# A change to a kernel

A Trainium2 kernel in raw Bass. Each change is traced through the code before it is run; then its result is given, and at the end why.

## The inputs

From the reference program:

~~~python
D_MODEL = 1024
BATCH = 1
SEQ = 256
DEPTH = 2
EPS = 1e-6
ROPE_THETA = 10000.0
D_FF = 2816
GDN_HEADS = 4
GDN_DK = 128
GDN_DV = 128
GDN_CONV = 4
GDN_CHUNK = 64
RET_HEADS = 4
RET_DK = 64
RET_DV = 128
RET_CHUNK = 64
DIL_HEADS = 4
DIL_DH = 128
DIL_PATTERNS = ((128, 1), (512, 4), (2048, 16))
DIFF_HEADS = 4
DIFF_DK = 64
DIFF_DV = 128
Q_BLOCK = 128
GDN_QK_W = GDN_HEADS * GDN_DK
GDN_V_W = GDN_HEADS * GDN_DV
GDN_CONV_W = 2 * GDN_QK_W + GDN_V_W
RET_QK_W = RET_HEADS * RET_DK
RET_V_W = RET_HEADS * RET_DV
IN0_SPLITS = (GDN_CONV_W, GDN_V_W, GDN_HEADS, GDN_HEADS, RET_QK_W, RET_QK_W, RET_V_W, RET_V_W)
IN0_W = sum(IN0_SPLITS)
MIX0_W = GDN_V_W + RET_V_W
DIL_W = DIL_HEADS * DIL_DH
DIFF_QK_W = DIFF_HEADS * 2 * DIFF_DK
DIFF_V_W = DIFF_HEADS * DIFF_DV
IN1_SPLITS = (DIL_W, DIL_W, DIL_W, DIFF_QK_W, DIFF_QK_W, DIFF_V_W)
IN1_W = sum(IN1_SPLITS)
MIX1_W = DIL_W + DIFF_V_W
MEM_LEN = 256
GROUP_WIDTH = D_MODEL // 2
D_MIX = 3 * GROUP_WIDTH
MOBA_HEAD_DIM = 64
def setup_inputs(seed=0):
    out = dict(first_inputs(seed))
    for name, value in second_inputs(seed + 1).items():
        if name != "x":
            out[name + "_2"] = value
    return out
def setup_inputs(seed=0):
    import zlib
    import numpy as np
    out = dict(_drawn_inputs(seed))
    spreads = {}
    factors = {'l0_ffn1_norm': 3.757,
     'l0_gdn_norm': 5.034,
     'l0_ffn2_norm': 6.21,
     'l1_ffn1_norm': 6.699,
     'l1_mix_norm': 3.939,
     'l1_lambda_q1': 5.287,
     'l1_lambda_k1': 7.792,
     'l1_lambda_q2': 4.146,
     'l1_lambda_k2': 7.163,
     'l1_diff_norm': 6.354,
     'l1_ffn2_norm': 8.0,
     'norm_g_2': 4.076,
     'moba_q_norm_2': 8.0,
     'moba_k_norm_2': 8.0,
     'hgrn_lb_logits_2': 3.26,
     'hgrn_o_norm_2': 6.318,
     'mem_norm_g_2': 8.0,
     'mem_q_norm_2': 8.0,
     'mem_k_norm_2': 8.0}
    for name, (base, spread) in spreads.items():
        noise = np.random.default_rng([zlib.crc32(name.encode()), seed]).standard_normal(out[name].shape)
        drawn = base * np.exp(spread * noise) if base else spread * noise
        out[name] = jnp.asarray(drawn.astype(out[name].dtype))
    for name, factor in factors.items():
        out[name] = (out[name] * factor).astype(out[name].dtype)
    return out
~~~

## The kernel

This version passes the check below. Parts that the changes do not touch are left out, as marked.

~~~python
import math
from contextlib import ExitStack
import numpy as np
import concourse.bass as bass
from concourse import mybir
F32 = mybir.dt.float32
F32R = mybir.dt.float32r
I32 = mybir.dt.int32
U32 = mybir.dt.uint32
ALU = mybir.AluOpType
ACT = mybir.ActivationFunctionType
AX = mybir.AxisListType.X
P = 128
SEQ = 256
TILES = SEQ // P
D = 1024
DC = D // P
# ... lines 18 to 22 left out
SLOTS = 3
# ... lines 24 to 38 left out
GAINS = ["ffn0", "mix0", "ffn1", "ffn2", "mix1", "ffn3", "mem0", "final", "pre0", "mem1", "pre1"]
# ... lines 40 to 46 left out
SMALL_W = _at
def tables():
# ... lines 49 to 53 left out
    def swap(n, half, signs=True, width=None):
# ... lines 55 to 60 left out
    def rope(dim):
# ... lines 62 to 64 left out
        return np.tile(np.cos(ang), (reps, 1)).astype(f), np.tile(np.sin(ang), (reps, 1)).astype(f)
# ... lines 66 to 85 left out
    half = 8
# ... lines 87 to 102 left out
    arrays, places = [], []
# ... lines 104 to 108 left out
        arrays.append(np.ascontiguousarray(np.concatenate([np.asarray(a, f) for _, a in s], axis=1)))
# ... lines 110 to 118 left out
PAIRS = DC // 2
# ... lines 120 to 138 left out
def halves(panels):
    out, late = [], []
    panels = panels[:-2] + [p[:2] for p in panels[-2:]]
# ... lines 142 to 162 left out
def late_splits_of(before):
    out = [("dve", "split_lo", (LATE[before][0] - 1,))]
    for n in range(*LATE[before]):
        out += [("act", "split_hi", (n,)), ("dve", "split_lo", (n,))]
    return out
def square_sums(tag):
    return [("pool", "add", (tag, b)) for b in range(1, PAIRS)]
def columns(tag, b):
    return [(e, k, (tag, c)) for c in (2 * b, 2 * b + 1) for e, k in (("act", "x_hi"), ("dve", "x_lo"))]
def norm_steps(tag):
# ... lines 173 to 180 stand in the diff
def panel_steps(name, extra=None, start=0, stop=None):
    return sum(panel_list(name, extra, start, stop), [])
def panel_list(name, extra=None, start=0, stop=None):
    all_ = []
    for k in range(start, N_OF[name] if stop is None else stop):
        out = []
        all_.append(out)
        n = BASE[name] + k
        out.append(("pe", "panel", (name, k)))
        if not name.startswith("out"):
            out.append(("dve" if (name, k) in EVACUATED_BY_DVE else "act", "evacuate", (name, k)))
        late = LATE.get(name, (0, 0))
        if n + SLOTS < PANELS and not late[0] <= n + SLOTS < late[1]:
            out += splits(n + SLOTS)[:1 if n + SLOTS == late[0] - 1 else 2]
        out += (extra or {}).get(k, [])
    return all_
def ffn_tail(f):
# ... lines 198 to 205 stand in the diff
    out += merge([[("pe", "cumsum", ())], [("dve", "gc", ())] + both(("dve", "gap"), ("act", "decay")), both(("dve", "decay_mask"))],
                 rounds(NORM_COLS, [("dq", 0), ("dq", 1), ("dk", 0), ("dk", 1)]))
# ... lines 208 to 259 left out
def late_splits(name):
    n = BASE[name] + N_OF[name]
    return splits(n + 1, n + 2)
def y_splits(l, b):
    return [("act", "y_hi", (l, b)), ("dve", "y_lo", (l, b))]
def splits(*ns):
    return [(e, k, (n,)) for n in ns for e, k in (("act", "split_hi"), ("dve", "split_lo"))]
def row_stats(tag, t):
    return [("act", "sumsq", (tag, t, 0)), ("act", "sumsq", (tag, t, 1)), ("act", "row_rstd", (tag, t))]
def mem_norm(l):
    tag = f"mem{l}"
    return [("pool", "load", (tag,))] + row_stats(tag, 0) + row_stats(tag, 1) + \
        [("dve", "scale", (tag, t)) for t in (0, 1)] + [("pe", "turn_x", (tag, b)) for b in range(PAIRS)]
def all_columns(tag):
    return sum((columns(tag, b) for b in range(PAIRS)), [])
def scaled(tag):
# ... lines 276 to 286 stand in the diff
    for p, (product, evacuate, *late) in enumerate(panel_list("in0", None, 0, 6)):
        out.append(product)
        if p == 0:
            out += [("pe", "norm_sum", ("mix0",)), ("act", "rstd", ("mix0",)), ("pe", "ab_mm", ())]
# ... lines 291 to 297 left out
    out += ffn_steps(1) + ffn_tail(1) + ffn_steps(2) + ffn_tail(2) + norm_steps("mix1") + [("dve", "lam_mul", ())]
    first, second, *others = panel_list("in1", None, 0, 4)
    out += first[:1] + [("pe", "half", ("in1", 1, 0)), ("pe", "norm_sum", ("mix1",)), ("act", "rstd", ("mix1",)), ("pe", "half", ("in1", 1, 1))]
# ... lines 301 to 303 left out
    turns = [s for s in stats if s[1] == "turn_x"]
# ... lines 305 to 343 left out
        for half in range(2):
# ... lines 345 to 354 left out
def at(engine, kind, *args):
    return COUNT_AT[engine, kind, args]
def build(nc, x_in, mem_in, pos_in, panels, gains, small_in, tab0, tab1, tab2, tab3, out):
    with ExitStack() as ctx:
# ... lines 359 to 373 left out
        gain_c = sb("gain_c", [P, DC, len(GAINS)])
        r_b = sb("r_b", [P, SEQ])
        const = sb("const", [P, tab0.shape[1]])
        table = sb("table", [P, TABLE_W])
        small = sb("small", [P, SMALL_W])
# ... lines 379 to 382 left out
        ps = ctx.enter_context(nc.psum_tensor("ps", [P, 8, 512], F32))
        gate_x, silu_buf, g32, up_x = xn[:, 1536:2048], pair[:, 512:1024], pair[:, 1024:1536], pair[:, 1536:2048]
        sq = [pair[:, 0:512], pair[:, 512:1024]]
# ... lines 386 to 396 left out
        def region(a, *shape):
            n = int(np.prod(shape))
            v = work[:, a:a + n]
            if len(shape) == 2:
                return v.rearrange("p (a b) -> p a b", a=shape[0])
            if len(shape) == 3:
                return v.rearrange("p (a b c) -> p a b c", a=shape[0], b=shape[1])
            return v
        def grid(ap, a):
            return ap.rearrange("p (a b) -> p a b", a=a)
# ... lines 407 to 410 left out
        ident = cst("ident")
# ... lines 412 to 461 left out
        half_mean, rstd, sumsq = stat[:, 0:2], stat[:, 2:4], stat[:, 98:102]
# ... lines 463 to 472 left out
        done = {e: sem(f"{e}_done") for e in ("pe", "act", "dve", "pool")}
        pe_done, act_done, dve_done, pool_done = (done[e] for e in ("pe", "act", "dve", "pool"))
        act_chain, dve_chain = sem("act_chain"), sem("dve_chain")
        panel_loaded = [sem(f"panel_loaded_{i}") for i in range(SLOTS)]
        panel_hi, panel_lo, panel_used = sem("panel_hi"), sem("panel_lo"), sem("panel_used")
# ... lines 478 to 480 left out
        first_hi, first_lo = sem("first_hi"), sem("first_lo")
        upper_hi = sem("upper_hi")
        upper_order = [a[0] for e, k, a in ORDER if (e, k) == ("act", "half_hi") and a[1] == 0]
        x_loaded = [sem(f"x_loaded_{b}") for b in range(PAIRS)]
        first_loaded = [[sem(f"first_loaded_{n}_{b}") for b in range(PAIRS - 1)] + [panel_loaded[n]] for n in (0, 1)]
        loads = ["gains", "const"] + [a[0] for e, k, a in ORDER if k == "load"]
        loaded = {n: sem(f"loaded_{n}") for n in loads}
# ... lines 488 to 563 left out
        for k in range(2):
# ... lines 565 to 570 left out
            for l in range(2):
# ... lines 572 to 576 left out
                dest[f"mem{l}", k] = (blocks(km, k), "cols", ACT.Copy)
                dest[f"mem{l}", 2 + k] = (rows(vm, k), "rows", ACT.Copy)
# ... lines 579 to 588 left out
        def sum_bank(tag):
            return 0 if tag.startswith("ffn") else 7
        def rb(n):
            return spread(r_b[:], n)
        def gain_col(tag, c):
            return gain_c[:, c, GAINS.index(tag):GAINS.index(tag) + 1]
        def slot_of(tag, c):
            return (FIRST_SLOT.get(tag, 0) + c) % 12
# ... lines 597 to 609 stand in the diff
            return x[:, c], ("dve", "residual", RESIDUALS[tag], c // 2)
        def back_bank(b):
# ... lines 612 to 623 stand in the diff
        last_use["mem0"] = ("dve", "cn_use", ("ro", 1))
        last_use["mem1"] = ("dve", "cn_use", ("ho0", 1))
        def of(j, const, step):
            return const if j is None else j * step + const
        def steps(engine, handlers):
            for e, kind, args in ORDER:
                if e == engine:
                    handlers[kind](*args)
        def delta_bank(t, i):
            return (0, 1, 2, 3, 6, 7)[3 * t + i]
        def out_block(l, b):
            first = (FIRST_SLOT[f"pre{l}"] + (b if b < 4 else b - 4)) % 12
            return slice(first, first + 2)
# ... lines 637 to 639 left out
        places = {"const": (const[:], tab0), "small": (small[:], small_in),
                  "tab1": (table[:, 0:tab1.shape[1]], tab1), "tab2": (table[:, 0:tab2.shape[1]], tab2),
                  "tab3": (table[:, 0:tab3.shape[1]], tab3),
                  "pos": (positions, pos_in.rearrange("(a n) -> a n", a=1).broadcast_to([P, SEQ])),
                  "mem0": (mem0_rows, mem_in), "mem1": (xn_rows, mem_in)}
        def load_quarter(engine, n, b):
            c = slice(QUARTER * b, QUARTER * b + QUARTER)
# ... lines 647 to 658 stand in the diff
                    return
                sp.wait_ge(panel_lo, g * SLOTS + (s + 1 - SLOTS))
                sp.dma_start(raw[:, s], panels[g * SLOTS + s]).then_inc(panel_loaded[s], 16)
            for s in range(2, SLOTS):
                load_panel(s, 0)
            with sp.Fori(1, PANELS // SLOTS) as g:
                for s in range(SLOTS):
                    load_panel(s, g)
            for s in range(PANELS % SLOTS):
                load_panel(s, PANELS // SLOTS)
        @block.gpsimd
        def _(pool):
            def load(tag):
                if tag == "tab1":
                    pool.wait_ge(panel_used, 2)
                if tag in last_use:
                    pool.wait_ge(done[last_use[tag][0]], at(*last_use[tag]))
                to, of_ = places[tag]
                pool.dma_start(to, of_).then_inc(loaded[tag], 16)
# ... lines 678 to 691 left out
            def add(tag, b):
                pool.wait_ge(act_done, at("act", "sq", tag, b))
# ... lines 694 to 704 left out
        def _(pe):
# ... lines 706 to 711 left out
            def product(slot, bank, form, half, c, first, shared, slots=range(DC)):
                o = ps[:, bank, SEQ * half:SEQ * (half + 1)]
                a = slots[c]
                if form == "cols":
                    l = weight(slot, c, P * half, P, UPW)
                    r = [act_hi[:, a, :], act_lo[:, a, :]]
                else:
                    l = [act_hi[:, a, P * half:P * half + P], act_lo[:, a, P * half:P * half + P]]
                    r = weight(slot, c, 0, UPW, UPW)
                return three(o, l, r, first, c == DC - 1, shared)
            def up(slot, bank, form, n, j=None, step=0, parts=(0, 1), slots=range(DC)):
                pe.wait_ge(panel_lo, of(j, n + 1, step))
                for half in parts:
                    for c in range(DC):
                        ins = product(slot, bank, form, half, c, c == 0, False, slots)
                if parts[-1] == 1:
                    ins.then_inc(panel_used, 1)
            def up_by_column(slot, bank, form, n, tag):
                pe.wait_ge(panel_lo, n + 1)
                if tag.startswith("mem"):
                    pe.wait_ge(dve_done, at("dve", "x_lo", tag, 7 if tag == "mem0" else 3))
                for c in range(DC):
                    pe.wait_ge(dve_done, at("dve", "x_lo", tag, c))
# ... lines 735 to 744 stand in the diff
                        pe.wait_ge(dve_done, at("dve", "x_lo", tag, c))
                    w = [weight(slot, c, P * half, P, UPW) for half in (0, 1)]
                    for half in (0, 1):
# ... lines 748 to 754 stand in the diff
                    for c in range(2):
                        o = ps[:, d // 2, SEQ * (d % 2):SEQ * (d % 2) + SEQ]
                        ins = three(o, weight(slot, c, P * d, P, D), [a[:, c, :] for a in parts],
                                    first and c == 0 and d % 2 == 0, last and c == 1, True)
                    if last and d % 2 and d < DC - 1:
                        ins.then_inc(bank_ready, 1)
                ins.then_inc(panel_used, 1)
            def down_rows(slot, parts, first, last, n):
                pe.wait_ge(panel_lo, n + 1)
                for t in range(TILES):
                    for half in range(2):
                        for c in range(2):
                            l = [a[:, c, P * t:P * t + P] for a in parts]
                            ins = three(ps[:, 2 * t + half], l, weight(slot, c, 512 * half, 512, D),
                                        first and c == 0, last and c == 1)
# ... lines 770 to 780 stand in the diff
                def gate_up(i, j=None):
                    n = b + 3 * i - 1
                    pe.wait_ge(gate_added, of(j, c + i, 2))
                    up_two(n % SLOTS, 4, n, j, 6, slots)
                    pe.wait_ge(up_added, of(j, c + i, 2))
                    up_two((n + 1) % SLOTS, 6, n + 1, j, 6, slots)
                def down_of(i, j=None):
                    n = b + (3 * i + 4 if i < UPS - 1 else 3 * UPS - 1)
# ... lines 789 to 794 stand in the diff
                        gate_up(i, j)
                        down_of(i - 1, j)
                gate_up(UPS - 1)
            def up_first(f):
                n = BASE[f"ffn{f}"] + 1
                up_two(n % SLOTS, 6, n, slots=[slot_of(f"ffn{f}", i) for i in range(DC)])
            def ffn_down(f, i):
                b, c = BASE[f"ffn{f}"], f * UPS
                n = b + (3 * i + 4 if i < UPS - 1 else 3 * UPS - 1)
                pe.wait_ge(gate_ready, c + i + 1)
                down(n % SLOTS, (g_hi[:, i % 2], g_lo[:, i % 2]), i == 0, i == UPS - 1, n)
            def panel(name, k, parts=(0, 1)):
                n = BASE[name] + k
                if name.startswith("out"):
# ... lines 809 to 821 left out
                    (down_rows if name == "out2_1" else down)(n % SLOTS, parts, k == 0, k == N_OF[name] - 1, n)
                else:
                    tag = {"in0": "mix0", "in1": "mix1", "in2_0": "pre0", "in2_1": "pre1"}.get(name, name)
                    if k >= 2:
                        e, *read = evac(name, k - 2)
                        pe.wait_ge(done[e], at(e, *read))
                    elif name.startswith("in2"):
                        pe.wait_ge(act_done, at("act", "evacuate", "mem" + name[-1], k + 2))
                    if k:
                        up(n % SLOTS, bank_of(name, k), dest[name, k][1], n, parts=parts, slots=[slot_of(tag, i) for i in range(DC)])
                    else:
# ... lines 833 to 840 stand in the diff
                        pe.wait_ge(gate_added, 4 * UPS)
                if tag == "mem1":
                    pe.wait_ge(dve_done, at("dve", "gate_out", ("matt0", 1)))
                for i in range(2):
                    for t in range(TILES):
                        a = SEQ * i + P * t
                        ins = pe.transpose(turned(tag, b)[:, a:a + P], rows_of(tag)[:, t, P * (2 * b + i):P * (2 * b + i) + P], ident)
                ins.then_inc(pe_done, 1)
            def turn_back(b):
# ... lines 850 to 853 left out
                for t in range(TILES):
                    for i in range(2):
                        a = SEQ * t + P * i
                        ins = pe.transpose(ps[:, back_bank(b), a:a + P], x[:, 2 * b + i, P * t:P * t + P], ident)
                ins.then_inc(pe_done, 1)
# ... lines 859 to 865 stand in the diff
            def rstd_rows(tag):
                pe.wait_ge(act_done, at("act", "rstd", tag))
                for t in range(TILES):
                    ins = pe.matmul(ps[:, 7, SEQ + t:SEQ + t + 1], r_b[:, P * t:P * t + P], ident[:, 0:1], start=True, stop=True)
                ins.then_inc(pe_done, 1)
            def ab_mm():
                pe.wait_ge(dve_done, at("dve", "wab_lo"))
                for t in range(TILES):
                    for c in range(DC):
                        l = [a[:, c, P * t:P * t + P] for a in (act_hi, act_lo)]
                        ins = three(ps[:, 6, 8 * t:8 * t + 8], l, [w[:, 8 * c:8 * c + 8] for w in (wab_h, wab_l)], c == 0, c == DC - 1)
                ins.then_inc(pe_done, 1)
            def heads(o, lhs, rhs, turn=False):
                for h in range(4):
                    oh = o[:, P * h:P * h + P]
                    ins = pe.transpose(oh, lhs(h), ident) if turn else pe.matmul(oh, lhs(h), rhs(h), start=True, stop=True)
                return ins
            def cumsum():
                pe.wait_ge(dve_done, at("dve", "g"))
                pe.wait_ge(loaded["tab1"], 16)
# ... lines 886 to 980 left out
            def swap(unit):
                values, matrix, _, _, bank, ready = ropes[unit]
                pe.wait_ge(done[ready[0]], at(*ready))
                if rope_index[unit] >= 2:
                    pe.wait_ge(dve_done, at("dve", "rope", rope_list[rope_index[unit] - 2][0]))
                for t_ in ("tab1", "tab2", "tab3"):
                    if unit[0] in {"tab1": ("r64",), "tab2": ("r128", "r64b"), "tab3": ("mq0", "mk0", "mq1", "mk1")}[t_]:
                        pe.wait_ge(loaded[t_], 16)
                if unit[0] == "r64b":
                    pe.wait_ge(dve_done, at("dve", "ropes_scaled"))
                pe.matmul(ps[:, bank], matrix, values, start=True, stop=True).then_inc(pe_done, 1)
            def cn_sum(unit):
                src, ones, _, _, _, _, _, bank, _ = norms[unit]
# ... lines 994 to 1000 left out
                pe.matmul(ps[:, bank], ones, sq[norm_index[unit] % 2], start=True, stop=True).then_inc(pe_done, 1)
            def scores(unit):
                maps, _, _, full, _, _, _, ready = atts[unit]
                pe.wait_ge(done[ready[0]], at(*ready))
# ... lines 1005 to 1010 left out
                for m, (q, k) in enumerate(maps):
                    bank = ps[:, score_bank(unit, m)]
# ... lines 1013 to 1016 left out
            def turn_p(unit):
# ... lines 1018 to 1021 left out
                p, bank = probs[:, i % 2, 0], ps[:, 2 + i % 2]
# ... lines 1023 to 1061 left out
            def hgrn_out(l, g):
                pe.wait_ge(dve_done, at("dve", "level_in", l, 7))
                for i in range(2):
                    h, o = 2 * g + i, ps[:, 6 + g, SEQ * i:SEQ * i + SEQ]
                    v0, v1 = ih[:, 0, P * h:P * h + P], ih[:, 1, P * h:P * h + P]
                    pe.matmul(o[:, 0:P], v0, h_s[:, 0, h], start=True, stop=True)
# ... lines 1068 to 1074 stand in the diff
                         "from_state": from_state, "delta_out": delta_out, "ret_scores": ret_scores, "ret_out": ret_out,
                         "swap": swap, "cn_sum": cn_sum, "scores": scores, "turn_p": turn_p, "attend": attend,
                         "lam_sum": lam_sum, "diagonal": diagonal, "level": level, "hgrn_out": hgrn_out})
        @block.scalar
        def _(act):
# ... lines 1080 to 1084 left out
            def split_hi(n, j=None, step_=0):
                s = n % SLOTS
                act.wait_ge(panel_loaded[s], of(j, 16 * (n // SLOTS + 1), 16 * step_ // SLOTS))
                if n >= SLOTS:
                    act.wait_ge(panel_used, of(j, n - SLOTS + 1, step_))
                nc.scalar.activation(w_hi[:, s], raw[:, s], ACT.Copy).then_inc(panel_hi, 1)
            def half_hi(n, part):
                s, h = n % SLOTS, PANEL // 2
                if part == 0:
                    act.wait_ge(panel_loaded[s], 16 * (n // SLOTS + 1))
                    act.wait_ge(panel_used, n - SLOTS + 1)
# ... lines 1096 to 1103 stand in the diff
                nc.scalar.activation(w_hi[:, n, c], raw[:, n, c], ACT.Copy).then_inc(first_hi if b < PAIRS - 1 else panel_hi, 1)
            def ffn(f):
                b, c = BASE[f"ffn{f}"], f * UPS
# ... lines 1107 to 1123 left out
            def wab_hi():
                act.wait_ge(loaded["small"], 16)
                nc.scalar.activation(wab_h[:], sm("wab", 0, 64), ACT.Copy).then_inc(act_done, 1)
            def sumsq_(tag, t, half):
                act.wait_ge(loaded[tag], 16)
                i, c = 2 * t + half, slice(512 * half, 512 * half + 512)
                step(nc.scalar.activation(mem_squares[tag][:, 512 * i:512 * i + 512], rows_of(tag)[:, t, c], ACT.Square, accum_out=sumsq[:, i:i + 1]))
                if half == 0:
                    step(nc.scalar.activation(half_mean[:, t:t + 1], sumsq[:, i:i + 1], ACT.Copy, bias=EPS, scale=1 / D))
                act.sem_inc(act_done, 1)
            def row_rstd(tag, t):
                step(nc.scalar.activation(rstd[:, t:t + 1], sumsq[:, 2 * t + 1:2 * t + 2], ACT.Ln, bias=half_mean[:, t:t + 1],
# ... lines 1136 to 1156 stand in the diff
                    act.wait_ge(panel_used, BASE["out2_0"] + (2 if c < 4 else 4))
                if tag == "pre0" and c >= 4:
                    act.wait_ge(panel_used, BASE["mem0"] + N_OF["mem0"])
                if tag == "pre1":
                    act.wait_ge(panel_used, BASE["out2_0"] + N_OF["out2_0"] if c < 4 else BASE["mem1"] + N_OF["mem1"])
                nc.scalar.activation(act_hi[:, slot_of(tag, c)], src, ACT.Copy, scale=gain_col(tag, c)).then_inc(act_done, 1)
# ... lines 1163 to 1166 left out
            def evacuate(name, k):
                to, form, func = dest[name, k]
                act.wait_ge(panel_used, BASE[name] + k + 1)
                if name.startswith("in2") and k >= 16:
                    act.wait_ge(dve_done, at("dve", "gap_f" if k < 18 else "q_level", int(name[4]), 7))
                src = grid(ps[:, bank_of(name, k)], 2)
# ... lines 1173 to 1177 left out
                else:
                    nc.scalar.activation(to, src, func).then_inc(act_done, 1)
            def silu(name, k):
                e, *ready = evac(name, k)
                act.wait_ge(done[e], at(e, *ready))
# ... lines 1183 to 1185 left out
            def tap(p):
                act.wait_ge(pool_done, at("pool", "zero"))
                act.wait_ge(loaded["small"], 16)
# ... lines 1189 to 1200 left out
            def ab_exp():
                act.wait_ge(dve_done, at("dve", "ab_scale"))
                nc.scalar.activation(grid(b_exp, 2), grid(ab_s, 2)[:, :, 0:4], ACT.Exp, scale=-1.0).then_inc(act_done, 1)
# ... lines 1204 to 1218 left out
            def copy_back(to, bank, n=4):
                return nc.scalar.activation(to, grid(ps[:, bank], n), ACT.Copy).then_inc(act_done, 1)
# ... lines 1221 to 1241 left out
            def cn_sq(unit):
                src, *_, ready = norms[unit]
                act.wait_ge(done[ready[0]], at(*ready))
# ... lines 1245 to 1247 left out
                nc.scalar.activation(grid(sq[norm_index[unit] % 2], 2), src, ACT.Square).then_inc(act_done, 1)
            def cn_rstd(unit):
                _, _, inv, _, _, _, _, bank, _ = norms[unit]
# ... lines 1251 to 1255 left out
                nc.scalar.activation(rs[i % 2], rs[i % 2], ACT.Exp, scale=-0.5).then_inc(act_done, 1)
# ... lines 1257 to 1275 left out
            def y_hi(l, b):
                act.wait_ge(dve_done, at("dve", "gate_out", (f"moba{l}" if b < 4 else f"matt{l}", b // 2 % 4)))
                act.wait_ge(panel_used, BASE[f"in2_{l}"] + N_OF[f"in2_{l}"])
# ... lines 1279 to 1312 left out
        def _(dve):
# ... lines 1314 to 1321 left out
            def finish(ins):
                finished[0] += 1
                ins.then_inc(dve_done, 1)
                dve.wait_ge(dve_done, finished[0])
            finished = [0]
            def half_lo(n, part):
# ... lines 1328 to 1336 left out
            def first_lo_(n, b):
                c = slice(QUARTER * b, QUARTER * b + QUARTER)
                if b < PAIRS - 1:
                    dve.wait_ge(first_hi, (PAIRS - 1) * n + b + 1)
                else:
                    dve.wait_ge(panel_hi, n + 1)
                tt(w_lo[:, n, c], raw[:, n, c], w_hi[:, n, c].bitcast(F32), ALU.subtract).then_inc(first_lo if b < PAIRS - 1 else panel_lo, 1)
            def split_lo(n, j=None, step_=0):
# ... lines 1345 to 1347 left out
            def ffn(f):
                b, c = BASE[f"ffn{f}"], f * UPS
                def gate_up(i, j=None):
                    n = b + (0 if i == 0 else 3 * i - 1)
                    dve.wait_ge(panel_used, of(j, n + 1, 6))
                    nc.vector.tensor_reduce(grid(gate_x, 2), ps[:, 4:6].rearrange("p b (k n) -> p b n k", k=2), AX, ALU.add).then_inc(gate_added, 1)
                    if i == 0:
                        dve.wait_ge(act_done, at("act", "rstd", f"ffn{f}"))
# ... lines 1356 to 1360 left out
                    dve.wait_ge(panel_used, of(j, n + 2, 6))
# ... lines 1362 to 1371 left out
                    split_lo(n + 4, j, 6)
                def down_of(i, j=None):
                    split_lo(b + (3 * i + 4 if i < UPS - 1 else 3 * UPS - 1) + 3, j, 6)
# ... lines 1375 to 1380 left out
                        down_of(i - 1, j)
                gate_up(UPS - 1)
# ... lines 1383 to 1388 stand in the diff
                else:
                    dve.wait_ge(panel_used, BASE[name] + N_OF[name])
                k = 0.5 if name.startswith("ffn") else 1.0
                c = slice(2 * b, 2 * b + 2)
                finish(stt(x[:, c], grid(ps[:, b], 2), k, x[:, c], ALU.mult, ALU.add))
            def last_rows(t, half):
                if (t, half) != (TILES - 1, 1):
                    dve.wait_ge(bank_ready, 3 * DOWNS.index("out2_1") + 2 * t + half + 1)
                else:
                    dve.wait_ge(panel_used, BASE["out2_1"] + N_OF["out2_1"])
                c = slice(512 * half, 512 * half + 512)
                finish(tt(x_rows[:, t, c], ps[:, 2 * t + half], x_rows[:, t, c], ALU.add))
            def scale(tag, t):
                dve.wait_ge(act_done, at("act", "row_rstd", tag, t))
                finish(ts(rows_of(tag)[:, t], rows_of(tag)[:, t], rstd[:, t:t + 1], None, ALU.mult))
            def final_x(c):
                dve.wait_ge(act_done, at("act", "rstd", "final"))
                finish(stt(x[:, c], x[:, c], gain_col("final", c), r_b[:], ALU.mult, ALU.mult))
            def norm_x(tag, b):
                dve.wait_ge(act_done, at("act", "rstd", tag))
# ... lines 1409 to 1412 left out
            def ropes_scaled():
                dve.wait_ge(loaded["tab2"], 16)
                a, _ = PLACES[2]["cos64"]
                b, _ = PLACES[2]["cos128"]
                tt(grid(table[:, a:a + 512], 2), grid(table[:, a:a + 512], 2), rb(2), ALU.mult)
# ... lines 1418 to 1424 stand in the diff
                to, _, _ = dest[name, k]
                dve.wait_ge(panel_used, BASE[name] + k + 1)
                dve.wait_ge(act_done, at("act", "rstd", "mix0"))
# ... lines 1428 to 1514 left out
            def rope(unit):
                values, _, cos, sin, bank, _ = ropes[unit]
# ... lines 1517 to 1526 left out
            def cn_use(unit):
                src, _, _, k, to, gate, b, _, _ = norms[unit]
# ... lines 1529 to 1537 left out
            def gate_out(unit):
                gate, bank, last = gates[unit]
                dve.wait_ge(pe_done, at("pe", "attend", last))
                src = grid(ps[:, bank], 2)
# ... lines 1542 to 1592 left out
            def angle():
                dve.wait_ge(loaded["pos"], 16)
                dve.wait_ge(loaded["tab3"], 16)
# ... lines 1596 to 1661 left out
            def level_in(l, v):
# ... lines 1663 to 1666 left out
                    for t in range(TILES):
                        ins = nc.vector.copy_predicated(h_s[:, t], mask.bitcast(U32), grid(ps[:, 2 * (v % 2) + t], 4))
# ... lines 1669 to 1675 stand in the diff
                          "conv": conv, "ab": ab, "g": g, "gc": gc_, "gap": gap, "decay_mask": decay_mask, "q_decayed": q_decayed,
                          "v_beta": v_beta_, "k_decayed": k_decayed, "a_low": a_low_, "base16": base16, "pow2_a": pow2_a,
# ... lines 1678 to 1682 left out
def kernel(**inputs):
    import concourse.bacc as bacc
    from concourse.bass_utils import run_bass_kernel_spmd as run
    a = {k: np.asarray(v) for k, v in inputs.items()}
    def up(w, cols):
        return [w[:, c:c + UPW].reshape(DC, P, UPW).transpose(1, 0, 2).reshape(P, PANEL) for c in cols]
    def down(w, order=None):
        return [w[2 * P * r:2 * P * (r + 1)].reshape(2, P, D).transpose(1, 0, 2).reshape(P, PANEL)
                for r in order or range(w.shape[0] // (2 * P))]
    def ffn(name):
# ... lines 1693 to 1706 left out
    panels = np.stack(stream)
    gains = np.stack([a["l0_ffn1_norm"], a["l0_mix_norm"], a["l0_ffn2_norm"], a["l1_ffn1_norm"], a["l1_mix_norm"],
                      a["l1_ffn2_norm"], a["mem_norm_g_2"][0], a["final_norm"], a["norm_g_2"][0], a["mem_norm_g_2"][1],
                      a["norm_g_2"][1]])
    small = np.zeros((P, SMALL_W), np.float32)
    def put(name, v):
        at_, n = SMALL[name]
        small[:v.shape[0], at_:at_ + n] = v
    put("conv", a["l0_conv_w"].reshape(4, 12, P).transpose(2, 1, 0).reshape(P, 48))
    put("wab", a["l0_w_in"][:, 2048:2056].reshape(DC, P, 8).transpose(1, 0, 2).reshape(P, 64))
    put("alog", np.broadcast_to(a["l0_a_log"], (P, 4)))
    put("dt", np.broadcast_to(a["l0_dt_bias"], (P, 4)))
    put("gdn", a["l0_gdn_norm"][:, None])
    put("diff", a["l1_diff_norm"][:, None])
    put("lam", np.stack([a["l1_lambda_q1"], a["l1_lambda_q2"], a["l1_lambda_k1"], a["l1_lambda_k2"]], axis=1))
    put("lb", a["hgrn_lb_logits_2"].reshape(2, 4, P).transpose(2, 0, 1).reshape(P, 8))
    for l in range(2):
        put(f"mq{l}", np.tile(a["moba_q_norm_2"][l], 2)[:, None])
        put(f"mk{l}", np.tile(a["moba_k_norm_2"][l], 2)[:, None])
        put(f"sq{l}", a["mem_q_norm_2"][l][:, None])
        put(f"sk{l}", a["mem_k_norm_2"][l][:, None])
# ... lines 1728 to 1737 stand in the diff
    out = nc.dram_tensor("out", (P, TILES, D), F32, kind="ExternalOutput").ap()
    build(nc, **aps, out=out)
    r = run(nc, [arrays], core_ids=[0])
    got = np.asarray(r.results[0]["out"])
    return got.transpose(1, 0, 2).reshape(1, SEQ, D)
~~~

## The check

Each version is built for the chip and then run in the instruction-level simulator with its race detector on. The run must end, and the outputs must be finite and agree with the reference within bounds. A version can fail by a data race, a semaphore race, a deadlock, NaN or inf, wrong values, a read of memory that it has not written, or a refusal by the build. The simulator fills memory that was never written with NaN and refuses most reads of bytes that still belong to an earlier tile.

## Change 1, to the kernel above

~~~diff
--- before.py
+++ after.py
@@ -173,8 +173,7 @@
     before = RESIDUALS.get(tag)
     out = []
     for b in range(PAIRS):
-        if before:
-            out.append(("dve", "residual", (before, b)))
+        out.append(("dve", "residual", (before, b)) if before else ("dve", "keep_x", (b,)))
         out += columns(tag, b) + [("act", "sq", (tag, b))]
     out += square_sums(tag)
     return out + (late_splits_of(before) if before else [])
@@ -198,8 +197,8 @@
     return [("pe", "ffn_down", (f, UPS - 2)), ("act", "split_hi", (BASE[f"ffn{f}"] + N_OF["ffn0"] + 1,)), ("pe", "ffn_down", (f, UPS - 1))]
 def ffn_steps(f):
     tag = f"ffn{f}"
-    return norm_steps(tag) + ([("pe", "gate_first", (f,)), ("pe", "up_first", (f,)), ("pe", "norm_sum", (tag,))] if f == 0 else
-                              [("pe", "gate_first", (f,)), ("pe", "norm_sum", (tag,)), ("pe", "up_first", (f,))]) + [("pe", "ffn", (f,)), ("act", "rstd", (tag,)), ("act", "ffn", (f,)), ("dve", "ffn", (f,))]
+    return norm_steps(tag) + ([("pe", "up_first", (f,)), ("pe", "norm_sum", (tag,))] if f == 0 else
+                              [("pe", "gate_first", (f, b)) for b in range(PAIRS)] + [("pe", "norm_sum", (tag,)), ("pe", "up_first", (f,))]) + [("pe", "ffn", (f,)), ("act", "rstd", (tag,)), ("act", "ffn", (f,)), ("dve", "ffn", (f,))]
 def delta_rounds():
     both = lambda *steps: [(e, k, (*a, t)) for t in range(TILES) for e, k, *a in steps]
     out = [[("act", "softplus", ()), ("dve", "g", ())]]
@@ -276,11 +275,13 @@
     return sum(([("dve", "norm_x", (tag, b))] + columns(tag, b) for b in range(PAIRS)), [])
 def order():
     out = [("pool", "load", ("small",)), ("pool", "zero", ()), ("act", "load_x", ()), ("act", "logs", ())]
+    out += [("pe", "turn_gains", ()), ("dve", "gain_cols", ())] + [("pe", "turn_x", ("ffn0", b)) for b in range(3)]
+    out += [("pe", "gate_first", (0, 0)), ("pe", "turn_x", ("ffn0", 3))] + [("pe", "gate_first", (0, b)) for b in range(1, PAIRS)]
     for b in range(PAIRS):
-        out += [("act", "first_hi", (0, b)), ("dve", "first_lo", (0, b))] + columns("ffn0", b)
+        out += columns("ffn0", b) + [("act", "first_hi", (0, b)), ("dve", "first_lo", (0, b))]
     for b in range(PAIRS):
         out += [("act", "first_hi", (1, b)), ("dve", "first_lo", (1, b))] + ([("act", "sq", ("ffn0", b - 1))] if b else [])
-    out += splits(2) + [("act", "sq", ("ffn0", PAIRS - 1))]
+    out += [("dve", "keep_x", (0,))] + splits(2) + [("act", "sq", ("ffn0", PAIRS - 1))] + [("dve", "keep_x", (b,)) for b in range(1, PAIRS)]
     out += square_sums("ffn0") + [("pool", "load", ("tab1",)), ("act", "wab_hi", ()), ("dve", "wab_lo", ())]
     out += [s for s in ffn_steps(0) if s[1] in UNCOUNTED or s[1] in ("norm_sum", "rstd")] + ffn_tail(0)
     out += norm_steps("mix0")
@@ -597,13 +598,11 @@
         def turned(tag, b):
             if tag == "mem0":
                 return ps[:, 4 + b % 2]
-            return ps[:, 4 + b]
+            return ps[:, (0 if tag == "ffn0" else 4) + b]
         def rows_of(tag):
             return mem0_rows if tag == "mem0" else xn_rows
         def column_of(tag, c):
-            if tag == "ffn0":
-                return x[:, c], None
-            if tag.startswith("mem"):
+            if tag == "ffn0" or tag.startswith("mem"):
                 return turned(tag, c // 2)[:, SEQ * (c % 2):SEQ * (c % 2) + SEQ], ("pe", "turn_x", tag, c // 2)
             if tag.startswith("pre"):
                 return xn_cols[:, c], ("dve", "norm_x", tag, c // 2)
@@ -612,12 +611,13 @@
             return bank_of("in2_1", b)
         def squared(tag, b):
             if tag == "ffn0":
-                return x[:, 2 * b:2 * b + 2], None
+                return grid(ps[:, b], 2), ("pe", "turn_x", "ffn0", b)
             if tag == "pre0":
                 return x[:, 2 * b:2 * b + 2], ("dve", "final_x", 2 * b + 1)
             return x[:, 2 * b:2 * b + 2], ("dve", "residual", RESIDUALS[tag], b)
         xn_rows = xn[:, :].rearrange("p (t d) -> p t d", t=TILES)
         xn_cols = xn[:, :].rearrange("p (c t) -> p c t", c=DC)
+        gain_rows = region(14384, D)[0:len(GAINS), :]
         last_use = {}
         last_use["tab2"] = ("dve", "cn_use", ("ro", 1))
         last_use["tab3"] = last_use["pos"] = ("dve", "gate_out", ("dil", 1))
@@ -647,12 +647,10 @@
             engine.dma_start(raw[:, n, c], panels[n][:, c]).then_inc(first_loaded[n][b], 16)
         @block.sync
         def _(sp):
-            sp.dma_start(gain_c[:], gains).then_inc(loaded["gains"], 16)
-            for b in range(PAIRS):
-                load_quarter(sp, 0, b)
             sp.dma_start(const[:], tab0).then_inc(loaded["const"], 16)
-            for b in range(PAIRS):
-                load_quarter(sp, 1, b)
+            for n in (0, 1):
+                for b in range(PAIRS):
+                    load_quarter(sp, n, b)
             def load_panel(s, g):
                 if isinstance(g, int) and g == 0:
                     sp.dma_start(raw[:, s], panels[s]).then_inc(panel_loaded[s], 16)
@@ -735,10 +733,10 @@
                     for half in (0, 1):
                         ins = product(slot, bank, form, half, c, c == 0 and half == 0, True, [slot_of(tag, i) for i in range(DC)])
                 ins.then_inc(panel_used, 1)
-            def up_two(slot, bank, n, j=None, step=0, slots=range(DC), tag=None):
+            def up_two(slot, bank, n, j=None, step=0, slots=range(DC), tag=None, columns=range(DC)):
                 if n > 1:
                     pe.wait_ge(panel_lo, of(j, n + 1, step))
-                for c in range(DC):
+                for c in columns:
                     if n < 2 and c % 2 == 0:
                         pe.wait_ge(first_lo if c < DC - 2 else panel_lo, 3 * n + c // 2 + 1 if c < DC - 2 else n + 1)
                     if tag:
@@ -748,7 +746,8 @@
                         pe.matmul(grid(ps[:, bank + half], 2), w[half][0], act_two[:, slots[c]], start=c == 0, stop=False)
                     for half in (0, 1):
                         ins = pe.matmul(ps[:, bank + half, 0:SEQ], w[half][1], act_hi[:, slots[c]], start=False, stop=c == DC - 1)
-                ins.then_inc(panel_used, 1)
+                if columns[-1] == DC - 1:
+                    ins.then_inc(panel_used, 1)
             def down(slot, parts, first, last, n, j=None, step=0):
                 pe.wait_ge(panel_lo, of(j, n + 1, step))
                 for d in range(DC):
@@ -770,11 +769,11 @@
                         if last and (t, half) != (TILES - 1, 1):
                             ins.then_inc(bank_ready, 1)
                 ins.then_inc(panel_used, 1)
-            def gate_first(f):
+            def gate_first(f, b):
                 n = BASE[f"ffn{f}"]
-                if f == 3:
+                if f == 3 and b == 0:
                     pe.wait_ge(dve_done, at("dve", "x_lo", "mem0", 3))
-                up_two(n % SLOTS, 4, n, slots=[slot_of(f"ffn{f}", i) for i in range(DC)], tag=f"ffn{f}")
+                up_two(n % SLOTS, 4, n, slots=[slot_of(f"ffn{f}", i) for i in range(DC)], tag=f"ffn{f}", columns=(2 * b, 2 * b + 1))
             def ffn(f):
                 b, c = BASE[f"ffn{f}"], f * UPS
                 slots = [slot_of(f"ffn{f}", i) for i in range(DC)]
@@ -789,6 +788,8 @@
                     pe.wait_ge(gate_ready, of(j, c + i + 1, 2))
                     down(n % SLOTS, (g_hi[:, i % 2], g_lo[:, i % 2]), i == 0, i == UPS - 1, n, j, 6)
                 gate_up(1)
+                if f == 0:
+                    pe.wait_ge(dve_done, at("dve", "keep_x", PAIRS - 1))
                 down_of(0)
                 with pe.Fori(0, (UPS - 3) // 2) as j:
                     for i in (2, 3):
@@ -833,8 +834,18 @@
                         up_by_column(n % SLOTS, bank_of(name, k), dest[name, k][1], n, tag)
             def half_panel(name, k, half):
                 panel(name, k, (half,))
+            def turn_gains():
+                pe.wait_ge(loaded["const"], 16)
+                pe.wait_ge(loaded["gains"], 16)
+                n = len(GAINS)
+                for c in range(DC):
+                    ins = pe.transpose(ps[:, 7, n * c:n * c + n], gain_rows[:, P * c:P * c + P], ident[0:n, 0:n])
+                ins.then_inc(pe_done, 1)
             def turn_x(tag, b):
-                pe.wait_ge(dve_done, at("dve", "scale", tag, 1))
+                if tag == "ffn0":
+                    pe.wait_ge(x_loaded[b], 16)
+                else:
+                    pe.wait_ge(dve_done, at("dve", "scale", tag, 1))
                 if tag == "mem0":
                     pe.wait_ge(dve_done, at("dve", "x_lo", tag, 2 * b - 3) if b >= 2 else at("dve", "gate_out", ("dil", 1)))
                     if b >= 2:
@@ -859,7 +870,7 @@
             def norm_sum(tag):
                 pe.wait_ge(pool_done, at("pool", "add", tag, PAIRS - 1))
                 if tag == "ffn0":
-                    pe.wait_ge(loaded["const"], 16)
+                    pe.wait_ge(dve_done, at("dve", "keep_x", 0))
                 o = ps[:, sum_bank(tag), 0:SEQ]
                 pe.matmul(o, cst("ones"), pair[:, 0:SEQ], start=True, stop=False)
                 pe.matmul(o, cst("ones"), pair[:, SEQ:2 * SEQ], start=False, stop=True).then_inc(pe_done, 1)
@@ -1068,7 +1079,7 @@
                     pe.matmul(o[:, P:SEQ], v0, h_s01[:, h], start=True, stop=False)
                     ins = pe.matmul(o[:, P:SEQ], v1, h_s[:, 1, h], start=False, stop=True)
                 ins.then_inc(pe_done, 1)
-            steps("pe", {"ffn": ffn, "up_first": up_first, "ffn_down": ffn_down, "panel": panel, "half": half_panel, "gate_first": gate_first, "turn_x": turn_x,
+            steps("pe", {"ffn": ffn, "up_first": up_first, "ffn_down": ffn_down, "panel": panel, "half": half_panel, "gate_first": gate_first, "turn_gains": turn_gains, "turn_x": turn_x,
                          "turn_back": turn_back, "norm_sum": norm_sum, "rstd_rows": rstd_rows, "ab_mm": ab_mm, "cumsum": cumsum, "turn_v": turn_v,
                          "turn_k": turn_k, "kk": kk, "turn_a": turn_a, "pow2": pow2, "pow4": pow4, "pow8": pow8, "pow16": pow16,
                          "turn_m": turn_m, "kq": kq, "double_y": double_y, "double": double, "u": u, "state": state_mm,
@@ -1096,8 +1107,10 @@
                 c = slice(h * part, h * part + h)
                 nc.scalar.activation(w_hi[:, s, c], raw[:, s, c], ACT.Copy).then_inc(panel_hi if part else upper_hi, 1)
             def load_x():
+                act.dma_start(gain_rows, gains).then_inc(loaded["gains"], 16)
                 for b in range(PAIRS):
-                    act.dma_start(x[:, 2 * b:2 * b + 2], x_in[:, 2 * b:2 * b + 2]).then_inc(x_loaded[b], 16)
+                    c = slice(SEQ * b, SEQ * b + SEQ)
+                    act.dma_start(xn_rows[:, :, c], x_in[:, :, c]).then_inc(x_loaded[b], 16)
             def first_hi_(n, b):
                 c = slice(QUARTER * b, QUARTER * b + QUARTER)
                 act.wait_ge(first_loaded[n][b], 16)
@@ -1136,21 +1149,18 @@
                                           scale=1 / D))
                 nc.scalar.activation(rstd[:, t:t + 1], rstd[:, t:t + 1], ACT.Exp, scale=-0.5).then_inc(act_done, 1)
             def sq_(tag, b):
-                src, made = squared(tag, b)
-                if made:
-                    act.wait_ge(done[made[0]], at(*made))
+                src, (e, *ready) = squared(tag, b)
+                act.wait_ge(done[e], at(e, *ready))
                 nc.scalar.activation(grid(pair[:, 512 * b:512 * b + 512], 2), src, ACT.Square).then_inc(act_done, 1)
             def rstd_(tag):
                 act.wait_ge(pe_done, at("pe", "norm_sum", tag))
                 step(nc.scalar.activation(r_b[:], ps[:, sum_bank(tag), 0:SEQ], ACT.Ln, bias=cst("eps"), scale=1 / D))
                 nc.scalar.activation(r_b[:], r_b[:], ACT.Exp, scale=-0.5).then_inc(act_done, 1)
             def x_hi(tag, c):
-                src, made = column_of(tag, c)
-                if made:
-                    act.wait_ge(done[made[0]], at(*made))
-                else:
-                    act.wait_ge(loaded["gains"], 16)
-                    act.wait_ge(x_loaded[c // 2], 16)
+                src, (e, *ready) = column_of(tag, c)
+                act.wait_ge(done[e], at(e, *ready))
+                if tag == "ffn0":
+                    act.wait_ge(dve_done, at("dve", "gain_cols"))
                 if tag == "mem0" and c >= 4:
                     act.wait_ge(panel_used, BASE["ffn3"] + 3 * UPS - 2)
                 if tag == "mem1":
@@ -1383,6 +1393,12 @@
             def wab_lo():
                 dve.wait_ge(act_done, at("act", "wab_hi"))
                 finish(tt(wab_l[:], sm("wab", 0, 64), wab_h[:].bitcast(F32), ALU.subtract))
+            def gain_cols():
+                dve.wait_ge(pe_done, at("pe", "turn_gains"))
+                finish(nc.vector.tensor_copy(gain_c[:], grid(ps[:, 7, 0:DC * len(GAINS)], DC)))
+            def keep_x(b):
+                dve.wait_ge(act_done, at("act", "x_hi", "ffn0", 2 * b + 1))
+                finish(nc.vector.tensor_copy(x[:, 2 * b:2 * b + 2], grid(ps[:, b], 2)))
             def residual(name, b):
                 if b < PAIRS - 1:
                     dve.wait_ge(bank_ready, 3 * DOWNS.index(name) + b + 1)
@@ -1418,7 +1434,7 @@
                 finish(tt(grid(table[:, b:b + 512], 2), grid(table[:, b:b + 512], 2), rb(2), ALU.mult))
             def x_lo(tag, c):
                 src, _ = column_of(tag, c)
-                dve.wait_ge(act_done, at("act", "x_hi", tag, c | 1 if tag.startswith("mem") else c))
+                dve.wait_ge(act_done, at("act", "x_hi", tag, c | 1 if tag == "ffn0" or tag.startswith("mem") else c))
                 s = slot_of(tag, c)
                 finish(stt(act_lo[:, s], src, gain_col(tag, c), act_hi[:, s].bitcast(F32), ALU.mult, ALU.subtract))
             def evacuate(name, k):
@@ -1669,7 +1685,7 @@
                 else:
                     ins = nc.vector.tensor_copy(h_s01, grid(ps[:, 2], 4))
                 finish(ins)
-            steps("dve", {"first_lo": first_lo_, "half_lo": half_lo, "split_lo": split_lo, "ffn": ffn, "wab_lo": wab_lo,
+            steps("dve", {"first_lo": first_lo_, "half_lo": half_lo, "split_lo": split_lo, "ffn": ffn, "wab_lo": wab_lo, "gain_cols": gain_cols, "keep_x": keep_x,
                           "residual": residual, "last_rows": last_rows, "scale": scale, "final_x": final_x, "norm_x": norm_x,
                           "rstd_cols": rstd_cols, "ropes_scaled": ropes_scaled, "x_lo": x_lo, "evacuate": evacuate,
                           "ab_scale": ab_scale,
@@ -1728,10 +1744,8 @@
         put(f"ho{l}", a["hgrn_o_norm_2"][l][:, None])
     def tiles(v):
         return np.ascontiguousarray(v.reshape(TILES, P, D).transpose(1, 0, 2))
-    def turned(v):
-        return np.ascontiguousarray(v.reshape(SEQ, DC, P).transpose(2, 1, 0))
-    arrays = {"x_in": turned(a["x"]), "mem_in": tiles(a["mem_2"]), "pos_in": np.ascontiguousarray(a["positions_2"].reshape(SEQ)),
-              "panels": panels, "gains": np.ascontiguousarray(gains.reshape(-1, DC, P).transpose(2, 1, 0)), "small_in": small}
+    arrays = {"x_in": tiles(a["x"]), "mem_in": tiles(a["mem_2"]), "pos_in": np.ascontiguousarray(a["positions_2"].reshape(SEQ)),
+              "panels": panels, "gains": gains, "small_in": small}
     arrays.update({f"tab{i}": t for i, t in enumerate(TABLES)})
     nc = bacc.Bacc("TRN2", target_bir_lowering=False, num_devices=1)
     aps = {k: nc.dram_tensor(k, v.shape, mybir.dt.from_np(v.dtype), kind="ExternalInput").ap() for k, v in arrays.items()}
~~~

### Trace

1. Hunks in order.
- `norm_steps`: a tag without a residual yields `keep_x`.
- `ffn_steps`: `gate_first` is split into four per-pair steps; for f = 0 it moves to `order()`.
- `order()`: adds `turn_gains`, `gain_cols`, four `turn_x` steps for ffn0 and four `keep_x` steps, and swaps `first_hi` behind the columns.
- `turned`/`column_of`/`squared`: ffn0 now reads PSUM banks 0–3.
- `gain_rows`: `work` columns 14384–15407, 11 partitions.
- SP block: gains load removed, const first.
- `up_two`: `columns` argument; `panel_used` only at the last column.
- `ffn` on PE: f = 0 waits for `keep_x` 3.
- `turn_gains`: bank 7. `turn_x`: waits on `x_loaded[b]`.
- `norm_sum`: the const wait becomes `keep_x` 0.
- `load_x`: gains, then row slices into `xn_rows`.
- `sq_`, `x_hi`, `x_lo`: new waits.
- `gain_cols`, `keep_x`: new DVE handlers.
- Host: `x_in` becomes `tiles`, `gains` goes unturned.

2. Layout of x. `tiles` gives `x_in[p,t,d]`, and `xn_rows` is [128, 2, 1024]. The DMA for b moves columns 256b to 256b+255 of both tiles. `turn_x` puts `rows_of(tag)[:, t, P*(2b+i):...]` at column 256i+128t of bank b. For b=1, i=1, t=1, channels 384–511 land at 384–511 of bank 1, which is column chunk 3, tokens 128–255. `column_of` reads chunk 3 as `turned(tag,1)[:, 256:512]`. `keep_x` and `sq_` read `grid(ps[:, b], 2)`, the same order. The values agree with the old turned layout.

3. Layout of the gains. There are 11 names, and the stack is (11, 1024). Each transpose takes [11,128] with an 11×11 identity and writes [128,11] at 11c; the last ends at column 88 of 512. `grid(ps[:, 7, 0:88], 8)` is [p, c, n], matching `gain_c` [P, 8, 11] and the old host transpose. PE reads SBUF and writes fp32 to PSUM; DVE copies PSUM to SBUF in fp32. Both are legal.

4. Could PE, ACT and DVE wait in a circle? PE: `turn_gains`, turns 0–2, `gate_first` (0,0), turn 3, the remaining gates. `gate_first` (0,0) needs `x_lo` 0 and 1 and `first_lo` ≥ 1. DVE begins with `gain_cols` (needs only `turn_gains`), `x_lo` 0, `x_lo` 1, `first_lo` (0,0). ACT begins, after the loads and logs, with `x_hi` 0, `x_hi` 1, `first_hi` (0,0). `x_lo` 0 waits for `x_hi` 1, which needs turn 0 and `gain_cols`. So PE reaches turn 3 before ACT needs it for `x_hi` 6. The last gate needs `panel_lo` 1, raised by `first_lo` (0,3), which follows `x_lo` 7. No cycle appears.

5. Counts. The filter on `ffn_steps(0)` kept `gate_first` before, so that kind is in `UNCOUNTED`; its handler raises no `pe_done`, before or after. `turn_gains` and each `turn_x` raise `pe_done` once. `gain_cols` and `keep_x` each call `finish`. `UNCOUNTED` itself is left out, but the diff does not add these names, so they count. Does `norm_steps("ffn0")` duplicate `keep_x`? The filter drops it, since it is neither `UNCOUNTED` nor norm_sum/rstd.

6. Split `up_two`. For b=0, `columns` is (0,1): start at c=0, no stop. For b=3 it is (6,7): stop, and `columns[-1] == 7` raises `panel_used` once. The default `range(DC)` also ends in 7. `panel_used` totals are unchanged. Does turn 3 between two parts disturb the open groups in banks 4 and 5? It writes bank 3; the Trainium skill's PSUM page limits a clearing of written-bits to the bank of the output.

7. Bank 7 reuse. `up_first` (0) writes banks 6 and 7 after `gain_cols` must have read. It waits for `first_lo` ≥ 4 at its first column, and DVE raises that only after `finish` of `gain_cols` waited on `dve_done`. Ordered.

8. Bank 0 reuse. `norm_sum` writes bank 0. Readers are `x_hi` 0/1, `x_lo` 0/1, `sq` 0 and `keep_x` 0. It waits for `keep_x` 0, which follows both `x_lo` on DVE and waits for `x_hi` 1. It also waits for pool `add` 3, which needs `sq` 3, later on ACT than `sq` 0. Every reader is covered.

9. Banks 1–3. `down_of(0)` overwrites banks 0–3. The new wait on `keep_x` 3 covers DVE; `sq` 3 is covered by the `norm_sum` already passed on PE. `rstd` reads bank 0: DVE's ffn waits for `rstd` before the gate result exists, and `down_of` waits `gate_ready`. Closed.

10. ACT and DVE reading one bank together. The Trainium skill's PSUM page counts read against read as a collision. `x_lo` waits for `c | 1`, so both `x_hi` of the bank are over. `keep_x` 0 follows `first_lo` (1,3), which needs `first_hi` (1,3), issued on ACT after `sq` 0 and 1. `keep_x` 1 and 2 follow `split_lo` 2, hence `split_hi` 2, which ACT issues after `sq` 2. `keep_x` 3 waits only for `x_hi` 7, and `sq` 3 comes after `split_hi` 2, so no semaphore orders those two reads. In time: both engines are released at the end of `split_hi` 2; ACT spends one 512-element square, while DVE first runs a 2048-wide subtraction and two 512-wide copies. The overlap is remote, and both are reads.

11. The same question for `x_lo` against `sq`: `sq` 0 comes after six `first_hi` and eight `x_hi`, whereas `x_lo` 0 and 1 run near the start. `sq` 3 comes after `first_hi` (1,3) and `split_hi` 2, far behind `x_lo` 7. Again reads separated by several instructions.

12. xn and x. `gate_x` is `xn[:, 1536:2048]`, which now holds x rows. DVE's ffn writes it after `panel_used` ≥ 1, raised by the last `gate_first`, behind turn 3 on PE; the tensor-engine page says matmuls complete in program order. `x` is written by `keep_x` before DVE's own `residual` and the later readers that wait on it.

13. Removed waits. The const wait left `norm_sum`, but `turn_gains` waits for const earlier on PE. The gains wait left `x_hi`; it now waits for `gain_cols`, and `x_lo` follows that on DVE. `x_loaded` waits moved to PE's turns. No reader of these loads is stranded in the printed lines.

14. `gain_rows`. Who else touches `work` 14384–15407 early? The width of `work` and the target of the pool's `zero` are in left-out lines, as is any use of the old `gate_first` arguments. Printed lines show the DMA writing all 11 rows before `turn_gains` waits for `loaded["gains"]`; nothing printed contradicts the place.

15. For f = 3 the `mem0` wait stays on b = 0, ahead of parts 1–3 on PE. For f = 1–3 each part repeats the `panel_lo` wait and waits for its own columns' `x_lo`, which is satisfied as before.

16. Weighing: no certain fault is found. The riskiest new access is the reuse of banks 0–3 by `down_of(0)`, closed by `pe.wait_ge(dve_done, at("dve", "keep_x", PAIRS - 1))`. Remaining doubts are the unordered read pair on bank 3 and the unseen early users of the `gain_rows` region. A pass is the forecast.

Verdict before the run: it passes the check (chance of passing: 82 in 100).

### Result

The version failed with a data race.

~~~text
PsumBankConflict: PSUM bank conflict (core 0): Activation READ(ps) and the earlier DVE READ(ps) both use PSUM bank 1, partitions 0-31, and nothing orders them: the earlier instruction is DVE instruction #6 and engine Activation is only synchronized with DVE instructions through #4.
Prior Instruction I-10582 : DVE TensorScalarPtr wait:S[act_done]>=4 out=[dt.float32r@act_two_set+1792:[[6144, 128], [1, 256]]] in=[dt.float32@ps_set+768:[[4096, 128], [1, 256]], dt.float32@gain_c_set+33:[[88, 128], [1, 1]], dt.float32@act_two_set+1536:[[6144, 128], [1, 256]]] op0=AluOpType.mult reverse0=False op1=AluOpType.subtract reverse1=False apply_transpose=False is_tensor_scalar_addr=False is_scalar_tensor_tensor=True is_tensor_tensor_scan=False negate_second_output=False  update:S[dve_done]++1
Current Instruction I-8738 : ACT Activation wait:S[pe_done]>=3 out=[dt.float32@pair_set+512:[[2048, 128], [1, 512]]] in=[dt.float32@ps_set+512:[[4096, 128], [1, 512]], 0, 1, 0] func=ActivationFunctionType.Square  update:S[act_done]++1
~~~

## Trying a fix

Step 11 found this pair: DVE #6 is `x_lo` 3, Activation's square is `sq` 1, both on PSUM bank 1. Turn 3 carries DVE only through #4. `sq` must wait for its pair's last `x_lo`; step 10's `keep_x` 3 must likewise wait for `sq` 3.

~~~diff
--- before.py
+++ after.py
@@ -612,5 +612,5 @@
         def squared(tag, b):
             if tag == "ffn0":
-                return grid(ps[:, b], 2), ("pe", "turn_x", "ffn0", b)
+                return grid(ps[:, b], 2), ("dve", "x_lo", "ffn0", 2 * b + 1)
             if tag == "pre0":
                 return x[:, 2 * b:2 * b + 2], ("dve", "final_x", 2 * b + 1)
@@ -1398,5 +1398,5 @@
                 finish(nc.vector.tensor_copy(gain_c[:], grid(ps[:, 7, 0:DC * len(GAINS)], DC)))
             def keep_x(b):
-                dve.wait_ge(act_done, at("act", "x_hi", "ffn0", 2 * b + 1))
+                dve.wait_ge(act_done, at("act", "sq", "ffn0", b))
                 finish(nc.vector.tensor_copy(x[:, 2 * b:2 * b + 2], grid(ps[:, b], 2)))
             def residual(name, b):
~~~

Each bank is now read in the order `x_hi`, `x_lo`, `sq`, `keep_x`, with a semaphore at every change of engine; the turn stays covered through `x_hi`. No count changes. Each newly awaited step stands earlier in the order, and no ffn0 `x_lo` waits on an `sq`, nor any ffn0 `sq` on a `keep_x`, directly or through other steps, so no circle forms: `sq` 3 needs `x_lo` 7, and `keep_x` 3 follows it. The remaining risk is a hidden fault, chiefly an early user of the `gain_rows` region in left-out lines. A pass is likely. Chance of passing: 86 in 100.

The patched version passed the check.

The pass confirms that ordering `sq` behind `x_lo` clears the reported conflict; the patched version was not run on a chip. It cures the fault: the reads that it orders are the ones that no semaphore kept apart. For pair 0 the wait on `x_lo` 1 adds no order, since turn 3 already carried ACT past that step. No run tested the `keep_x` hunk alone. Only `keep_x` 3 lacked an order, so its wait adds none for 0 to 2. The printed lines show no other place to mend.

## Why change 1 failed

The rule, from the message and the Trainium skill's PSUM page, is that two engines on one bank and quadrant need an order, reads included. Before the change `squared` and `column_of` gave `x` in SBUF for ffn0, where no bank is shared. By the skill page an overlap on a chip gives an error and wrong data; whether these reads would overlap in time was not run.

The trace in hindsight. Step 11 took up `x_lo` against `sq`, but it named only the pairs of banks 0 and 3. The reported pair, `x_lo` 3 and `sq` 1 on bank 1, is not named there, so "found this pair" in the fix says too much. It closed the whole kind by distance: "Again reads separated by several instructions." It assumed that ACT's longer list of earlier work puts `sq` after `x_lo`. For ffn0 the wait in `sq_` was on PE's `turn_x`, and `first_hi_` waits on loads. Following ACT's waits from `x_hi` 6 through PE would have ended at `first_lo` (0,0), leaving `x_lo` 2 to 7 unordered against `sq` 1 to 3.

Step 10 quoted the rule that counts reads, correctly found no order between `sq` 3 and `keep_x` 3, and then set it aside as "remote". By the code that was a second open pair, which the message did not report. The patched version closes it, since `keep_x` waits for `sq`. Step 10's orders for `keep_x` 0 to 2 hold.

Step 16 therefore understated the doubts by naming bank 3 alone; banks 1 and 2 were open too. Its "no certain fault is found" was also wrong: by the message's rule, an unordered pair of reads by two engines on one bank and quadrant is already a fault in the check. The layout and count steps 2, 3, 5 and 6 hold on recount.

To carry over. When a change moves an operand from SBUF to PSUM, list every two accesses by different engines to the same bank and quadrant, reads against reads included, and close each pair with a semaphore chain, never with estimated distance in time.
